# Natural-layout value projection of the dilated heads regrouped to 512 columns, front-end pipeline reordered, and scheduler timing margins added

A Trainium2 kernel in Tile, reviewed for correctness before it was run.

## The reference

~~~python
import math
import jax, jax.numpy as jnp
from jax import lax
import numpy as np
D_MODEL = 1024
BATCH = 1
SEQ = 1024
DEPTH = 1
HEAD_DIM = 64
DIL_GROUPS = ((128, 1), (512, 4), (2048, 16))
DIL_HEADS_PER_GROUP = 4
N_DIL_HEADS = DIL_HEADS_PER_GROUP * len(DIL_GROUPS)
N_SB_HEADS = 8
DIL_WIDTH = N_DIL_HEADS * HEAD_DIM
DIL_OUT_WIDTH = DIL_HEADS_PER_GROUP * HEAD_DIM
SB_WIDTH = N_SB_HEADS * HEAD_DIM
D_FF = 4 * D_MODEL
BLOCK = 128
RMS_EPS = 1e-6
NEG_INF = -1e30
IN_COLS = 3 * DIL_WIDTH + 3 * SB_WIDTH + 2 * D_MODEL
SPLITS = (DIL_WIDTH, 2 * DIL_WIDTH, 3 * DIL_WIDTH,
          3 * DIL_WIDTH + SB_WIDTH, 3 * DIL_WIDTH + 2 * SB_WIDTH, 3 * DIL_WIDTH + 3 * SB_WIDTH,
          3 * DIL_WIDTH + 3 * SB_WIDTH + D_MODEL)
kernel_name = "hybrid_dilated_stickbreaking_gated_block"
def rmsnorm(x, g):
    xf = x.astype(jnp.float32)
    y = xf * lax.rsqrt(jnp.mean(xf * xf, axis=-1, keepdims=True) + RMS_EPS)
    return (y * g.astype(jnp.float32)).astype(x.dtype)
def alibi_slopes(n):
    return jnp.exp2(-8.0 * jnp.arange(1, n + 1, dtype=jnp.float32) / n)
def dilated_window_group(q, k, v, slopes, window, dilation):
    b, s, h, dh = q.shape
    n_steps = window // dilation
    nb = -(-s // (dilation * BLOCK))
    sub_len = nb * BLOCK
    s_pad = sub_len * dilation
    def to_blocks(t):
        t = jnp.pad(t, ((0, 0), (0, s_pad - s), (0, 0), (0, 0)))
        t = t.reshape(b, sub_len, dilation, h, dh)
        t = t.transpose(0, 2, 3, 1, 4)
        return t.reshape(b, dilation, h, nb, BLOCK, dh)
    qb, kb, vb = to_blocks(q), to_blocks(k), to_blocks(v)
    def with_prev(t):
        prev = jnp.pad(t[:, :, :, :-1], ((0, 0), (0, 0), (0, 0), (1, 0), (0, 0), (0, 0)))
        return jnp.concatenate([prev, t], axis=4)
    kk, vv = with_prev(kb), with_prev(vb)
    scores = jnp.einsum('brhnqd,brhnkd->brhnqk', qb, kk).astype(jnp.float32) / math.sqrt(dh)
    qi = jnp.arange(BLOCK)[:, None]
    kj = jnp.arange(2 * BLOCK)[None, :]
    steps = qi + BLOCK - kj
    key_sub_idx = jnp.arange(nb)[:, None, None] * BLOCK + kj[None] - BLOCK
    valid = (steps >= 0) & (steps <= n_steps) & (key_sub_idx >= 0)
    bias = -slopes[:, None, None].astype(jnp.float32) * (steps * dilation).astype(jnp.float32)
    logits = scores + bias[None, None, :, None]
    logits = jnp.where(valid[None, None, None], logits, NEG_INF)
    lse = jax.nn.logsumexp(logits, axis=-1)
    p = jnp.exp(logits - lse[..., None])
    o = jnp.einsum('brhnqk,brhnkd->brhnqd', p.astype(v.dtype), vv)
    def from_blocks(t):
        extra = t.shape[5:]
        t = t.reshape((b, dilation, h, sub_len) + extra)
        t = jnp.moveaxis(t, 3, 1)
        t = t.reshape((b, s_pad, h) + extra)
        return t[:, :s]
    return from_blocks(o), from_blocks(lse)
def dilated_attention(q, k, v):
    b, s = q.shape[:2]
    slopes = alibi_slopes(N_DIL_HEADS)
    outs, lses = [], []
    for g, (window, dilation) in enumerate(DIL_GROUPS):
        sl = slice(g * DIL_HEADS_PER_GROUP, (g + 1) * DIL_HEADS_PER_GROUP)
        o, l = dilated_window_group(q[:, :, sl], k[:, :, sl], v[:, :, sl], slopes[sl], window, dilation)
        outs.append(o)
        lses.append(l)
    o_all = jnp.stack(outs, axis=0).astype(jnp.float32)
    w = jax.nn.softmax(jnp.stack(lses, axis=0), axis=0)
    out = jnp.sum(w[..., None] * o_all, axis=0).astype(q.dtype)
    return out.reshape(b, s, DIL_OUT_WIDTH)
def stick_breaking_attention(q, k, v):
    b, s, h, dh = q.shape
    nb = s // BLOCK
    scale = 1.0 / math.sqrt(dh)
    kt = k.transpose(0, 2, 1, 3)
    vt = v.transpose(0, 2, 1, 3)
    q_blocks = q.transpose(0, 2, 1, 3).reshape(b, h, nb, BLOCK, dh).transpose(2, 0, 1, 3, 4)
    key_pos = jnp.arange(s)
    def one_block(args):
        i, q_blk = args
        z = jnp.einsum('bhqd,bhkd->bhqk', q_blk, kt).astype(jnp.float32) * scale
        q_pos = i * BLOCK + jnp.arange(BLOCK)
        causal = key_pos[None, :] < q_pos[:, None]
        log_one_minus = jnp.where(causal, jax.nn.log_sigmoid(-z), 0.0)
        suffix = lax.cumsum(log_one_minus, axis=3, reverse=True) - log_one_minus
        log_a = jax.nn.log_sigmoid(z) + suffix
        a = jnp.where(causal, jnp.exp(log_a), 0.0)
        return jnp.einsum('bhqk,bhkd->bhqd', a.astype(vt.dtype), vt)
    o_blocks = lax.map(one_block, (jnp.arange(nb), q_blocks))
    return o_blocks.transpose(1, 0, 3, 2, 4).reshape(b, s, h * dh)
def setup_inputs(seed: int = 0) -> dict:
    key = jax.random.key(seed)
    ks = jax.random.split(key, 12)
    f32 = jnp.float32
    x = jax.random.normal(ks[0], (BATCH, SEQ, D_MODEL), f32)
    norm_mix_g = 1.0 + 0.02 * jax.random.normal(ks[1], (DEPTH, D_MODEL), f32)
    w_in = jax.random.normal(ks[2], (DEPTH, D_MODEL, IN_COLS), f32) * D_MODEL ** -0.5
    b_gate = 0.02 * jax.random.normal(ks[3], (DEPTH, 2 * D_MODEL), f32)
    w_up_dil = jax.random.normal(ks[4], (DEPTH, DIL_OUT_WIDTH, D_MODEL), f32) * DIL_OUT_WIDTH ** -0.5
    w_up_sb = jax.random.normal(ks[5], (DEPTH, SB_WIDTH, D_MODEL), f32) * SB_WIDTH ** -0.5
    w_out = jax.random.normal(ks[6], (DEPTH, D_MODEL, D_MODEL), f32) * D_MODEL ** -0.5
    norm_mlp_g = 1.0 + 0.02 * jax.random.normal(ks[7], (DEPTH, D_MODEL), f32)
    w_mlp_in = jax.random.normal(ks[8], (DEPTH, D_MODEL, D_FF), f32) * D_MODEL ** -0.5
    w_mlp_out = jax.random.normal(ks[9], (DEPTH, D_FF, D_MODEL), f32) * D_FF ** -0.5
    norm_final_g = 1.0 + 0.02 * jax.random.normal(ks[10], (D_MODEL,), f32)
    return {"x": x, "norm_mix_g": norm_mix_g, "w_in": w_in, "b_gate": b_gate,
            "w_up_dil": w_up_dil, "w_up_sb": w_up_sb, "w_out": w_out,
            "norm_mlp_g": norm_mlp_g, "w_mlp_in": w_mlp_in, "w_mlp_out": w_mlp_out,
            "norm_final_g": norm_final_g}
def reference(x, norm_mix_g, w_in, b_gate, w_up_dil, w_up_sb, w_out,
              norm_mlp_g, w_mlp_in, w_mlp_out, norm_final_g):
    b, s, _ = x.shape
    for layer in range(DEPTH):
        h = rmsnorm(x, norm_mix_g[layer])
        proj = h @ w_in[layer]
        q_a, k_a, v_a, q_b, k_b, v_b, gl_a, gl_b = jnp.split(proj, SPLITS, axis=-1)
        heads_a = lambda t: t.reshape(b, s, N_DIL_HEADS, HEAD_DIM)
        heads_b = lambda t: t.reshape(b, s, N_SB_HEADS, HEAD_DIM)
        o_a = dilated_attention(heads_a(q_a), heads_a(k_a), heads_a(v_a))
        o_b = stick_breaking_attention(heads_b(q_b), heads_b(k_b), heads_b(v_b))
        bg_a, bg_b = jnp.split(b_gate[layer], 2)
        g_a = jax.nn.sigmoid(gl_a + bg_a)
        g_b = jax.nn.sigmoid(gl_b + bg_b)
        merged = g_a * (o_a @ w_up_dil[layer]) + g_b * (o_b @ w_up_sb[layer])
        x = x + merged @ w_out[layer]
        h2 = rmsnorm(x, norm_mlp_g[layer])
        x = x + jnp.square(jax.nn.relu(h2 @ w_mlp_in[layer])) @ w_mlp_out[layer]
    return rmsnorm(x, norm_final_g)
_drawn_inputs = setup_inputs
def setup_inputs(seed=0):
    import zlib
    import numpy as np
    out = dict(_drawn_inputs(seed))
    spreads = {}
    factors = {'norm_mix_g': 5.111, 'b_gate': 8.0, 'norm_mlp_g': 3.287, 'norm_final_g': 2.914}
    for name, (base, spread) in spreads.items():
        noise = np.random.default_rng([zlib.crc32(name.encode()), seed]).standard_normal(out[name].shape)
        drawn = base * np.exp(spread * noise) if base else spread * noise
        out[name] = __import__('jax').numpy.asarray(drawn.astype(out[name].dtype))
    for name, factor in factors.items():
        out[name] = (out[name] * factor).astype(out[name].dtype)
    return out
~~~

## The kernel before

This version passed the check below.

Parts that the change does not touch are left out, as marked.

~~~python
import math
from contextlib import ExitStack
import numpy as np
import concourse.bass as bass
import concourse.tile as tile
from concourse import mybir
from concourse._compat import with_exitstack
F32 = mybir.dt.float32
F32R = mybir.dt.float32r
AF = mybir.ActivationFunctionType
ALU = mybir.AluOpType
AX = mybir.AxisListType
S = 1024
D = 1024
DFF = 4096
HD = 64
EPS = 1e-6
BIG = 1e30
NSLOT = 102
TICK = 10240 / 3
WARM = 3060
NEAR = 20e3
NX = 3
NWARM = 9
NQ = 3
HE = 'ddd'
SE = 'dp'
HSLACK = 40000.0
RAW = 2
NLOAD = 35e3
NSUM = 25e3
NPART = 20e3
PA = 'p'
PL = "d"
MC = 0
OPE = "pd"
HPE = (0, 0)
DPE = "d"
WC = 'pd'
JE = "d"
VLE = 'd'
WLE = 'dddp'
DSE = "d"
SLE = "d"
VDE = "p"
CBE = "d"
SBP = "dddddddd"
G0 = 4
GW = 8
GT = 8
LW = False
LT = True
SLACK = 14000.0
BANK = 3500.0
WINDOW = {'pe': 60000.0, 'act': 45000.0, 'dve': 50000.0, 'pool': 55000.0, 'sync': 25000.0}
WSB = {'pe': 60000.0, 'act': 50000.0, 'dve': 60000.0, 'pool': 55000.0, 'sync': 60000.0}
WMLP = {'pe': 45000.0, 'act': 15000.0, 'dve': 40000.0, 'pool': 30000.0, 'sync': 40000.0}
ORDER = "d0:1111 d1:2121 d2:2121 d3:2121 d4:2121 d5:2121 sb w s0:1313 s1:1313 s2:1313 s3:2222"
FILL = "D0 D1 D2 G0 D3 G1 D4 D5 G2 S0 V3 G3 S1 G4 S2 V4 G5 S3 G6 G7 U0 U1 U2 U7 U3 U5 U6 U4"
COMB = {(1, 0): (0, 0), (1, 1): (1, 0), (2, 0): (0, 1), (2, 1): (1, 1)}
CSLACK = 40000.0
NE = 4
FIRST = 2
STEPS = (1, 3, 4, 5, 6)
EARLY = (5, 6, 7, 7, 7)
CHUNKS = (4, 4, 4, 4)
class Plan:
    def __init__(self, window):
        self.ops = []
        self.window = window
        self.last = {}
        self.pos = 0.0
        self.near = {}
        self.slack = SLACK
    def engine(self, eng, name):
        plan = self
        class Proxy:
            def __getattr__(self, method):
                fn = getattr(eng, method)
                def call(*args, **kw):
                    plan.record(name, method, fn, args, kw)
                return call
        return Proxy()
    @staticmethod
    def region(ap):
# ... lines 86 to 90 left out
        off = ap.offset
        if getattr(t, "tag_meta", None) is not None and bass.MemoryType.DRAM not in str(t.space):
            p0, n = ap.start_partition(), dims[0][1]
            lo = hi = off % row
# ... lines 95 to 154 left out
    @staticmethod
    def latency(src, dst, transpose, dma):
        if dma:
            return 910.0
# ... lines 159 to 201 left out
    TABLE = {"Exp": 1, "Sigmoid": 2, "Sqrt": 3}
    def issue(self):
# ... lines 204 to 230 left out
        for i in range(n - 1, -1, -1):
            o = ops[i]
            if o[0] == "pe":
                due[i] = o[8] - o[5]
                continue
            d = o[8] + o[14]
            for x in succ[i]:
                d = min(d, due[x] - self.latency(o[0], ops[x][0], ops[x][1].__name__ == "transpose", o[9]))
            for j in o[4]:
                if ops[j][0] == "pe" and "rb" not in ops[j][7][0].name:
                    d = min(d, ops[j][8] + BANK)
            due[i] = d - o[5] - (2000.0 if o[9] else 0.0)
        free = dict(cap)
        live = set()
        ready, heads = {}, {}
        for i in range(n):
            if need[i] == 0:
                heapq.heappush(ready.setdefault(ops[i][0], []), (due[i], i))
        idle = {e: True for e in sorted(set(o[0] for o in ops))}
        for e in idle:
            ready.setdefault(e, [])
        events = []
        t = 0.0
        started = [False] * n
# ... lines 255 to 260 left out
        def can(i):
            new = {}
            for x in ops[i][7]:
                if x.name in users and x.name not in live:
                    new[x.tag] = new.get(x.tag, 0) + 1
            for tag, c in new.items():
# ... lines 267 to 269 left out
        while len(order) < n:
# ... lines 271 to 273 left out
            for e in idle:
                if not idle[e]:
                    continue
                lst = ready[e]
                skipped = []
                pick = None
                while lst:
                    i = heapq.heappop(lst)[1]
                    if ops[i][8] - ops[head][8] > ops[i][12]:
                        skipped.append(i)
                        continue
                    if can(i) and not (ops[i][11] and t < port):
                        pick = i
                        break
                    skipped.append(i)
                for s in skipped:
                    heapq.heappush(lst, (due[s], s))
                if pick is None:
                    continue
                o = ops[pick]
                for x in o[7]:
                    if x.name in users and x.name not in live:
                        live.add(x.name)
                        free[x.tag] -= 1
                        used[x.tag][head:span[x.name][0]] += 1
                started[pick] = True
                order.append(pick)
                idle[e] = False
                moved = True
                end = t + o[5]
                if o[10] and o[10] != table:
                    table = o[10]
                    end += 1283.0
                if e == "pe":
                    if ham.get(int(t / TICK) - 1, 0.0) < WARM:
                        end += o[5]
                    if t > last_pe + 1.0:
                        end += 55.0
                    last_pe = end
                    x0 = t
                    while x0 < end:
                        k = int(x0 / TICK + 1e-9)
                        x1 = min(end, (k + 1) * TICK)
                        ham[k] = ham.get(k, 0.0) + o[13] * (x1 - x0) / (end - t)
                        x0 = x1
                if o[11]:
                    port = end
                heapq.heappush(events, (end, seq, "free", pick))
                if o[9]:
                    dma = max(end + 650.0, dma) + o[9] / 360.0
                    end = dma
                heapq.heappush(events, (end + 90.0, seq + 1, "done", pick))
                for x in succ[pick]:
                    heapq.heappush(events, (end + self.latency(e, ops[x][0], ops[x][1].__name__ == "transpose", o[9]),
                                            seq + 2, "seen", x))
                seq += 3
            if moved:
                continue
            if not events:
                raise RuntimeError(f"no instruction can start: {ops[head][0]} {head} of {n}")
            t, _, kind, v = heapq.heappop(events)
            batch = [(kind, v)]
            while events and events[0][0] <= t:
                batch.append(heapq.heappop(events)[2:])
            for kind, v in batch:
                if kind == "free":
                    idle[ops[v][0]] = True
                    continue
                if kind == "done":
                    for x in ops[v][7]:
                        if x.name in users:
                            users[x.name] -= 1
# ... lines 346 to 348 left out
                if kind == "seen":
                    need[v] -= 1
                    if need[v] == 0:
                        heapq.heappush(ready[ops[v][0]], (due[v], v))
        self.span = t
        for i in order:
            o = ops[i]
            o[1](*o[2], **o[3])
@with_exitstack
def hybrid_block(ctx, tc, xT, w_t, w_vn, w_up, w_o, w_mi, w_mo, gains, bgate, out):
    nc = tc.nc
    cst = ctx.enter_context(tc.tile_pool(name="cst", bufs=1))
    U = ctx.enter_context(tc.tile_pool(name="U", bufs=NSLOT))
    small = ctx.enter_context(tc.tile_pool(name="small", bufs=1))
    dram = ctx.enter_context(tc.tile_pool(name="dram", bufs=1, space=bass.MemoryType.DRAM))
    tiny = ctx.enter_context(tc.tile_pool(name="tiny", bufs=4))
    PS = bass.MemoryType.PSUM
    psc = ctx.enter_context(tc.tile_pool(name="psc", bufs=8, space=PS))
    def u2(name, dt=F32R):
        return U.tile([128, 512], dt, name=name, tag="u")
    def f(ap):
        return ap.bitcast(F32)
    def mm_tile(name):
        return psc.tile([128, 512], F32, name=name, tag="sc")
    def bank():
        return psc.tile([128, 512], F32, name="bank", tag="sc")
    ident = cst.tile([128, 128], F32, name="ident")
    ones = cst.tile([128, 1], F32, name="ones")
    gsb = cst.tile([128, 3, 8], F32, name="gsb")
    bg = cst.tile([128, 16], F32, name="bg")
    zero1 = cst.tile([128, 1], F32, name="zero1")
    eps = cst.tile([128, 1], F32, name="eps")
    idle = cst.tile([128, 128], F32, name="idle")
    plan = Plan(WINDOW)
    act, dve, pool, pe = (plan.engine(nc.scalar, "act"), plan.engine(nc.vector, "dve"),
                          plan.engine(nc.gpsimd, "pool"), plan.engine(nc.tensor, "pe"))
    sync = plan.engine(nc.sync, "sync")
    def halve(t):
        hi, lo = u2("hi"), u2("lo")
        act.activation(hi, t, AF.Copy)
        dve.tensor_sub(lo, t, f(hi))
        return hi, lo
    def weight(src, kts, name, n=128, e="d"):
        step = 512 // n
        res = []
        for k0 in range(0, kts, step):
            kk = min(step, kts - k0)
            raw, hi, lo = (U.tile([128, kk, n], dt, name=name, tag="u", padded_shape=[128, step, n])
                           for dt in (F32, F32R, F32R))
            sync.dma_start(raw, src[:, k0:k0 + kk])
            act.activation(hi, raw, AF.Copy)
            eng(e).tensor_sub(lo, raw, f(hi))
            res += [(hi[:, k], lo[:, k]) for k in range(kk)]
# ... lines 402 to 410 left out
    def eng(x):
        return pool if x == "p" else dve
    def halve_w(t, eng=None):
        hi, lo = (block(t.shape[1], F32R) for _ in range(2))
        act.activation(hi, t, AF.Copy)
        (eng or dve).tensor_sub(lo, t, f(hi))
        return hi, lo
    def block(n, dt=F32):
        return U.tile([128, n, 128], dt, name="ws", tag="u", padded_shape=[128, 4, 128])
    def load_blocks(srcs):
# ... lines 421 to 425 left out
        return res
    def lefts(a11, a12, a21, a22, m=None, eng=None):
        s1, s2, s3, s4 = (block(a11.shape[1]) for _ in range(4))
        e = eng or dve
# ... lines 430 to 435 left out
        return m[0], m[1], ms4, m22, ms1, ms2, ms3
    def product(bank, am, bm, first):
        n = len(bm)
        for i in range(n):
            hi, lo = am[0][:, i], am[1][:, i]
            pe.matmul(bank, hi, bm[i][0], start=first and i == 0, stop=False, skip_group_check=True)
            pe.matmul(bank, hi, bm[i][1], start=False, stop=False, skip_group_check=True)
            pe.matmul(bank, lo, bm[i][0], start=False, stop=i == n - 1, skip_group_check=True)
    def keep(src):
        t = u2("pk", F32)
        act.activation(t, src, AF.Copy)
        return t
    def split(src, name):
        hi = u2(name + "h")
        lo = u2(name + "l")
        act.activation(hi, src, AF.Copy)
        dve.tensor_sub(lo, src, f(hi))
        return hi, lo
    def squares(nt, count, group, last=False):
        one = mm_tile("ss")
        calls, accs = [], []
        def add(x):
# ... lines 458 to 464 left out
            calls.append(x)
            if len(calls) % group and len(calls) < count and not (last and len(calls) == count - 1):
                return
            for t in range(n):
# ... lines 469 to 472 left out
    def rstd(one, nt):
        sm = tiny.tile([128, 3, 4], F32, name="sm", tag="sm")[:, :, 0:nt]
        ms, y, t = sm[:, 0], sm[:, 1], sm[:, 2]
        act.activation(y, one[:, 0:nt], AF.Sqrt, scale=1.0 / D, bias=eps)
        dve.tensor_scalar(ms, one[:, 0:nt], 1.0 / D, EPS, op0=ALU.mult, op1=ALU.add)
        dve.reciprocal(y, y)
        dve.scalar_tensor_tensor(t, y, -0.5, ms, op0=ALU.mult, op1=ALU.mult)
        dve.tensor_mul(t, t, y)
        dve.scalar_tensor_tensor(y, t, 1.5, y, op0=ALU.add, op1=ALU.mult)
        rb = psc.tile([128, 512], F32, name="rb", tag="sc")[:, 0:128 * nt]
        for i in range(nt):
            pe.matmul(rb[:, 128 * i:128 * i + 128], y[:, i:i + 1].to_broadcast([128, 128]), ident,
                      start=True, stop=True)
        return rb, y
    vdr = [dram.tile([S, 256], F32, name=f"vdr{i}") for i in range(NX)]
    def vnat_product(w, hq):
        ps = mm_tile("vps")
        for k in range(8):
            for j in range(2):
                hi, lo = (x[:, 128 * j:128 * j + 128] for x in hq[k])
                pj = ps[:, 256 * j:256 * j + 256]
                pe.matmul(pj, hi, w[k][0], start=k == 0 and j == 0, stop=False, skip_group_check=True)
                pe.matmul(pj, hi, w[k][1], start=False, stop=False, skip_group_check=True)
                pe.matmul(pj, lo, w[k][0], start=False, stop=k == 7, skip_group_check=True)
        return ps
    def vnat_store(i, t2, ps, scale=None):
        vt = u2("vt", F32)
        if scale is None:
            act.activation(vt, ps, AF.Copy)
        else:
            for j in range(2):
                act.activation(vt[:, 256 * j:256 * j + 256], ps[:, 256 * j:256 * j + 256], AF.Copy,
                               scale=scale[:, j:j + 1])
        pool.dma_start(vdr[i][256 * t2:256 * t2 + 256].rearrange("(j p) d -> p j d", j=2),
                       vt.rearrange("p (j d) -> p j d", j=2))
    dve.memset(idle, 0.0)
    ps = mm_tile("idle")
    for _ in range(NWARM):
        pe.matmul(ps[:, 0:128], idle, idle, start=True, stop=True)
    pool.memset(ident, 0.0)
    pool.affine_select(ident, ident, pattern=[[-1, 128]], compare_op=ALU.not_equal, fill=1.0, base=0,
                       channel_multiplier=1)
    pool.memset(ones, 1.0)
    pool.memset(zero1, 0.0)
    pool.memset(eps, EPS)
    sync.dma_start(gsb, gains)
    h = [[(u2("hh"), u2("hl")) for _ in range(8 if c == 0 else 4)] for c in range(2)]
    ht = [[(u2("hh"), u2("hl")) for _ in range(4)] for _ in range(4)]
    wv = [[] for _ in range(NX)]
    def wv_part(i, kp):
        wv[i].extend(weight(w_vn[i, kp // 2][:, 2 * (kp % 2):2 * (kp % 2) + 2], 2, "wv", n=256))
    normed, later = [], []
    for q in range(4):
        xs, hq = [], []
        for kp in range(4):
            xt = u2("xt", F32).rearrange("p (k t) -> p k t", k=2)
            sync.dma_start(xt, xT[2 * kp:2 * kp + 2, :, 256 * q:256 * q + 256].rearrange("k p t -> p k t"))
            xs.append(xt)
            if q >= RAW:
                continue
            hi, lo = (u2("hx").rearrange("p (k t) -> p k t", k=2) for _ in range(2))
            for j in range(2):
                g = gsb[:, 0, 2 * kp + j:2 * kp + j + 1]
                act.activation(hi[:, j], xs[kp][:, j], AF.Copy, scale=g)
                dve.scalar_tensor_tensor(lo[:, j], xs[kp][:, j], g, f(hi[:, j]), op0=ALU.mult, op1=ALU.subtract)
                hq.append((hi[:, j], lo[:, j]))
            if q == 0:
                wv_part(0, kp)
        if q < RAW:
            first = vnat_product(wv[0], hq)
        ssq, add = squares(2, 4, G0)
        for kp in range(4):
            add(xs[kp].rearrange("p k t -> p (k t)"))
        rs, y = rstd(ssq, 2)
        if q == 0:
            sync.dma_start(bg, bgate)
        if q < RAW:
            for i in range(NQ):
                if q == 0 and i:
                    for kp in range(4):
                        wv_part(i, kp)
                vnat_store(i, q, vnat_product(wv[i], hq) if i else first, y)
        o = 256 * (q % 2)
        ns = []
        for kp in range(4):
            t = u2("n", F32).rearrange("p (k t) -> p k t", k=2)
            ns.append(t)
            if q > 1 and q >= RAW and kp < 2:
                hi, lo = (u2("hx").rearrange("p (k t) -> p k t", k=2) for _ in range(2))
            for j in range(2):
                k = 2 * kp + j
                dve.scalar_tensor_tensor(t[:, j], xs[kp][:, j], gsb[:, 0, k:k + 1], rs, op0=ALU.mult, op1=ALU.mult)
                if q > 1 and kp < 2 and q < RAW:
                    continue
                if q > 1 and kp < 2:
                    dst = hi[:, j], lo[:, j]
                else:
                    dst = tuple(x[:, o:o + 256] for x in h[q // 2][k % (8 if q < 2 else 4)])
                act.activation(dst[0], t[:, j], AF.Copy)
                eng(SE[j]).tensor_sub(dst[1], t[:, j], f(dst[0]))
                if q >= RAW:
                    hq.append(dst)
        normed.append(ns)
        later.append(hq if q >= RAW else [tuple(x[:, o:o + 256] for x in hk) for hk in h[0]])
        if q > 1:
            plan.slack = HSLACK
            for kp in range(2):
                b11, b21, b12, b22 = normed[q - 2][kp], normed[q - 2][kp + 2], ns[kp], ns[kp + 2]
                t1, t2, t3, t4 = (u2("n", F32).rearrange("p (k t) -> p k t", k=2) for _ in range(4))
                for d, x, y in ((t1, b12, b11), (t2, b22, t1), (t3, b22, b12), (t4, b21, t2)):
                    eng(HE[1]).tensor_sub(d, x, y)
                for m, t in ((1, t2), (2, t3), (0, t1), (3, t4)):
                    for j in range(2):
                        hi, lo = (x[:, o:o + 256] for x in ht[m][2 * kp + j])
                        act.activation(hi, t[:, j], AF.Copy)
                        eng(HE[2]).tensor_sub(lo, t[:, j], f(hi))
            plan.slack = SLACK
        if q >= RAW:
            for i in range(NQ):
                vnat_store(i, q, vnat_product(wv[i], hq))
    for i in range(NQ, NX):
        for kp in range(4):
            wv_part(i, kp)
        for q in range(4):
            vnat_store(i, q, vnat_product(wv[i], later[q]))
    hx_op = [h[0][0:4], h[0][4:8], h[1], ht[3], ht[0], ht[1], ht[2]]
    steps, steps2 = (u2(n, F32) for n in ("steps", "steps2"))
    iot = U.tile([128, 512], mybir.dt.int32, name="iot", tag="u")
    pool.iota(iot[:, 0:256], pattern=[[-1, 256]], base=128, channel_multiplier=1)
    for i in range(2):
        m = steps[:, 256 * i:256 * i + 256]
        dve.tensor_copy(m, iot[:, 0:256])
        pool.affine_select(m, m, pattern=[[-1, 256]], compare_op=ALU.is_ge, fill=BIG, base=128, channel_multiplier=1)
        pool.affine_select(m, m, pattern=[[1, 256]], compare_op=ALU.is_ge, fill=BIG, base=0, channel_multiplier=-1)
    for i in range(4):
        m = steps2[:, 128 * i:128 * i + 128]
        dve.tensor_copy(m, iot[:, 128:256])
        pool.affine_select(m, m, pattern=[[-1, 128]], compare_op=ALU.is_ge, fill=BIG, base=0, channel_multiplier=1)
        pool.affine_select(m[:, 0:64], m[:, 0:64], pattern=[[0, 64]], compare_op=ALU.is_ge, fill=BIG, base=63,
                           channel_multiplier=-1)
    def seven(tiles, sink):
        plan.near = {"sync": NLOAD}
        a11, a12, a21, a22 = load_blocks([w_t[t][:, 4 * j:4 * j + 4] for t in tiles for j in range(2)])
        plan.near = {}
        b0, b1 = (mm_tile("bank") for _ in range(2))
        pa, pl = eng(PA), eng(PL)
        def near_w(t):
            plan.near = {"act": NPART, "dve": NPART, "pool": NPART}
            res = halve_w(t, pl)
            plan.near = {}
            return res
        product(b0, near_w(a11), hx_op[0], True)
# ... lines 625 to 629 left out
        s1, s2, s3, s4 = (block(4) for _ in range(4))
        plan.near = {"pool": NSUM, "dve": NSUM}
        pa.tensor_add(s1, a21, a22)
        pa.tensor_sub(s2, s1, a11)
        pa.tensor_sub(s3, a11, a21)
        pa.tensor_sub(s4, a12, s2)
        plan.near = {}
        product(b0, near_w(s2), hx_op[5], False)
        b21 = keep(b0)
        b2 = mm_tile("bank")
        product(b2, near_w(s3), hx_op[6], True)
        yield
# ... lines 642 to 652 left out
    gdr = dram.tile([16, 2, 128, 512], F32, name="gdr")
# ... lines 654 to 657 left out
    def gate_pair(n):
        return seven((30 + 2 * n, 31 + 2 * n), lambda i, c, src: gate_sink(2 * n + i, c, src))
    def new_vs():
        return [U.tile([128, 2, 2, 128], F32R, name="vs", tag="u") for _ in range(4)]
    def vs_split(vs, q, r):
        act.activation(vs[q][:, :, :, 0:64], r, AF.Copy)
        eng(VLE).tensor_sub(vs[q][:, :, :, 64:128], r, f(vs[q][:, :, :, 0:64]))
    def vs_load(i, c0, g):
        vs = new_vs()
        raws = []
        for half in range(2):
            raw = U.tile([128, 4, 128], F32, name="vraw", tag="u")
            src = vdr[i][:, c0:c0 + 128]
            if g == 0:
                pool.dma_start(raw, src.rearrange("(b u) d -> u b d", u=128)[:, 4 * half:4 * half + 4])
            elif g == 1:
                v = src.rearrange("(n u r) d -> u r n d", n=2, r=4)
                for r in range(2):
                    pool.dma_start(raw[:, 2 * r:2 * r + 2], v[:, 2 * half + r])
            else:
                v = src.rearrange("(u c s) d -> s u c d", c=8, s=2)
                for s in range(2):
                    pool.dma_start(raw[64 * s:64 * s + 64], v[s, :, 4 * half:4 * half + 4])
            raws.append(raw)
        for q4 in range(4):
            vs_split(vs, q4, raws[q4 // 2][:, 2 * (q4 % 2):2 * (q4 % 2) + 2].rearrange("p b (h d) -> p b h d", h=2))
        return vs
    def nat_src(ps, g):
        if g == 0:
# ... lines 687 to 690 left out
    def perm_dst(tiles, g, c):
        if g == 0:
            return [(tiles[c], slice(None))]
        if g == 1:
            return [(tiles[i].rearrange("p (r n u) -> p r n u", r=2, n=2)[:, :, c], slice(2 * i, 2 * i + 2))
                    for i in range(2)]
        return [(tiles[i].rearrange("p (r u) -> p r u", r=8)[:, :, 32 * c:32 * c + 32], slice(8 * i, 8 * i + 8))
                for i in range(2)]
    vt = {}
    def v_pair(n, g):
        for i in range(2):
            vt[n, i] = [None] * 2
        def sink(i, c, src):
            v = vt[n, i]
            if g:
                for t in range(2):
                    v[t] = v[t] or u2("vt", F32)
                for dst, sl in perm_dst(v, g, c):
                    act.activation(dst, nat_src(src, g)[:, sl], AF.Copy)
            else:
                v[c] = keep(src) if bass.MemoryType.PSUM in str(src.tensor.space) else src
        first = 12 + 2 * n if n < 3 else 20 + 2 * n
        return seven((first, first + 1), sink)
    def vs_turn(n, i, steps):
        v, vs = vt.pop((n, i)), new_vs()
        if steps:
            d = [u2("vd", F32) for _ in range(2)]
# ... lines 718 to 722 left out
        for c in range(2):
            tr = psc.tile([128, 512], F32, name="vtr", tag="sc")
# ... lines 725 to 727 left out
            for q in range(2):
                vs_split(vs, 2 * c + q, r[:, 2 * q:2 * q + 2])
        return vs
    pdr = dram.tile([10, 2, 2, 2, 128, 512], F32, name="pdr")
    def qk_pair(pair, tq, tk, g):
        part = [[[None] * 2 for _ in range(2)] for _ in range(2)]
        seen = [0, 0]
        def store(i, t):
            for j in range(2):
                sync.dma_start(pdr[pair, i, j, t], f(part[i][j][t]))
        def sink(i, c, ps):
# ... lines 739 to 741 left out
            src = nat_src(ps, g)
            e = eng(DSE if bass.MemoryType.PSUM not in str(ps.tensor.space) else "d")
            his, los = (perm_dst(part[i][j], g, c) for j in range(2))
            for (dst, sl), _ in zip(his, los):
                if i:
                    act.activation(dst, src[:, sl] if g else src, AF.Copy)
                else:
                    act.activation(dst, src[:, sl] if g else src, AF.Copy, scale=-0.125)
# ... lines 750 to 787 left out
    udil = dram.tile([3, 2, 2, 128, 512], F32, name="udil")
    stat = small.tile([128, 2, 96], F32, name="stat")
    def dil_head(g, slot, qk, vs, ut, dense):
# ... lines 791 to 795 left out
        for c in range(2):
            es = {}
            for bk in range(2 if g < 2 else 1):
                sc = psc.tile([128, 512], F32, name="sc", tag="sc")
# ... lines 800 to 852 left out
            po = psc.tile([128, 512], F32, name="po", tag="sc")
            first = True
            for bi, bank in enumerate(banks):
                tr = psc.tile([128, 512], F32, name="tr", tag="sc")
# ... lines 857 to 890 left out
    odr = dram.tile([2, 4, 128, 512], F32, name="odr")
# ... lines 892 to 895 left out
    def sb_front(c, qk, at):
        def step(qi):
# ... lines 898 to 900 left out
            for kc in range(nch):
                n = min(512, nk - 512 * kc)
                sc = psc.tile([128, 512], F32, name="sc", tag="sc")
# ... lines 904 to 919 left out
    def sb_back(pr, hd, c, vs, at):
        nkb = 4 * c + 4
        po = psc.tile([128, 512], F32, name="po", tag="sc")
        def step(kb):
            q0 = max(0, kb - 4 * c)
            tr = psc.tile([128, 512], F32, name="tr", tag="sc")
# ... lines 926 to 944 left out
    sdr = dram.tile([2, 3, 4, 8, 128], F32, name="sdr")
    wdr = dram.tile([3, 4, 8, 128], F32, name="wdr")
    def weights():
        st_ps = psc.tile([128, 512], F32, name="stps", tag="sc")
# ... lines 949 to 979 left out
        for g in range(3):
            dve.tensor_mul(ee[g], ee[g], dt)
            sync.dma_start(wdr[g].rearrange("s b u -> (s b) u"), ee[g])
    oa = [[None] * 2 for _ in range(2)]
    def combine(pr, n):
        plan.slack = CSLACK
        acc = None
        for g in range(3):
            x, wb = u2("ut", F32), u2("wb", F32)
# ... lines 989 to 995 left out
            else:
                acc = x
        plan.slack = SLACK
        oa[n][pr] = acc
    og = [None, None]
    ga = [[None] * 8 for _ in range(2)]
    def gated(ps, i, j, c):
        gt = u2("gl", F32)
# ... lines 1004 to 1007 left out
    def up(j):
        w = weight(w_up[j][:, 0:2], 2, "wu", e=WLE[1])
        for c in range(2):
            og[c] = og[c] or [split(t, "oo") for t in oa[c]]
# ... lines 1012 to 1021 left out
    def fill_step():
        while queue and (queue[0][0][0] != "U" or all(oa[0] + oa[1])):
            if next(queue[0][1], queue) is None:
                return
            queue.pop(0)
# ... lines 1027 to 1032 left out
    for item in ORDER.split():
        kind, n = item[0], [int(x) for x in item[1:].split(":")[0] if x.isdigit()]
        if item == "sb":
            plan.window = WSB
        elif kind == "x":
            while queue and queue[0][0] != item[1:]:
                fill_step()
        elif kind == "w":
            weights()
        elif kind == "c":
            combine(*n)
        elif kind == "d":
            n = n[0]
            g = n // 2
            drain(f"V{g}")
            drain(f"D{n}")
            vs = vs_load(g, 128 * (n % 2), g) if g < NX else vs_turn(g, n % 2, False)
            steps_at = item.split(":")[1]
            ut = [u2("ut", F32) for _ in range(2)]
            for hd in range(2):
                def dense(c):
                    for _ in range(int(steps_at[2 * hd + c])):
                        fill_step()
                qk, load = head(n, hd)
                for t in range(2):
                    load(t)
                dil_head(g, 2 * (n % 2) + hd, qk, vs, ut, dense)
            for c in range(2):
                sync.dma_start(udil[g, n % 2, c], ut[c])
# ... lines 1062 to 1064 left out
    LASTP = halves[-1][0]
    def front(i):
        pr, hd, c, _ = halves[i]
        if pr not in ready:
            drain(f"V{3 + pr // 2}")
            drain(f"S{pr}")
            ready[pr] = vs_turn(3 + pr // 2, pr % 2, True)
        if (pr, hd) not in heads:
            heads[pr, hd] = head(6 + pr, hd)
        qk, load = heads[pr, hd]
# ... lines 1075 to 1093 left out
    while queue:
        fill_step()
    plan.window = WMLP
    mg = [[None] * 8 for _ in range(2)]
    oo = [[None] * 4 for _ in range(2)]
    for pr in sorted(range(4), key=lambda i: i == LASTP):
        for c in range(2):
# ... lines 1101 to 1103 left out
            oo[c][pr] = split(t, "oo")
    wu = [None] * 8
    for c, j in [(c, j) for c in range(2) for j in range(8)] if MC else [(c, j) for j in range(8) for c in range(2)]:
        if c == 0:
            wu[j] = weight(w_up[j][:, 2:6], 4, "wu", e=WLE[2])
        ps = bank()
        proj(ps, wu[j], oo[c])
# ... lines 1111 to 1113 left out
    xdr = dram.tile([2, 8, 128, 512], F32, name="xdr")
    udr = dram.tile([16, 7, 128, 512], F32, name="udr")
    wo = [None] * 8
    x1 = [[None] * 8 for _ in range(2)]
    h2 = [u2("h2n", F32) for _ in range(8)]
    hm = [None] * 7
    def finish(t):
        act.activation(t, t, AF.Relu)
        act.activation(t, t, AF.Square)
    def hidden_first(p):
        m = [halve_w(t) for t in load_blocks([w_mi[2 * p, :, 0:4], w_mi[2 * p, :, 4:8]])]
        return m, bank(), mm_tile("bank")
    def hidden_11(m, b0, b1):
        product(b0, m[0], hm[0], True)
# ... lines 1128 to 1201 left out
    for c, o, n in ((0, 0, 512), (1, 0, 256), (1, 256, 256)):
# ... lines 1203 to 1247 left out
        for _ in operands(b12, b22, cs, eng(OPE[1])):
            pass
    def hidden_pair(p, last, early=None):
        srcs = [w_mi[2 * p + i, :, 4 * j:4 * j + 4] for i in range(2) for j in range(2)]
        blocks = load_blocks(srcs)
# ... lines 1253 to 1327 left out
    def down_end(p0, n):
        bm = rights(p0, n)
        def result(c, o, n, rs):
            for k in range(8):
                if k % (512 // n) == 0:
                    y = u2("y", F32).rearrange("p (k t) -> p k t", t=n)
                dve.scalar_tensor_tensor(y[:, k % (512 // n)], x1[c][k][:, o:o + n], gsb[:, 2, k:k + 1], rs,
                                         op0=ALU.mult, op1=ALU.mult)
                if (k + 1) % (512 // n) == 0:
# ... lines 1337 to 1339 left out
        for dp in range(4):
# ... lines 1341 to 1345 left out
            dve.tensor_sub(s4, a12, s2)
            b0, b1, b2 = bank(), mm_tile("bank"), bank()
            x11, x21, x22 = x1[0][2 * dp], x1[0][2 * dp + 1], x1[1][2 * dp + 1]
            product(b0, halve_w(a11), bm[0], True)
# ... lines 1350 to 1363 left out
        for o in (0, 256):
            ssq, add = squares(2, 8, GT, LT)
            cs = slice(o, o + 256)
            for i, m in enumerate((4, 2)):
                for dp in range(4):
                    b0 = left[dp][0][:, cs]
                    product(b0, am[dp][i], [(hi[:, cs], lo[:, cs]) for hi, lo in bm[m]], False)
                    x = x1[1][2 * dp + 1 - i][:, cs]
                    gain(x, b0)
                    add(x)
            rs = rstd(ssq, 2)[0]
            result(*todo)
            todo = (1, o, 256, rs)
        result(*todo)
    at = 0
    for n in CHUNKS:
        (down_end if at + n == 16 else down_chunk)(at, n)
        at += n
    with tc.manual_schedule():
        plan.issue()
def layouts(x, norm_mix_g, w_in, b_gate, w_up_dil, w_up_sb, w_out, norm_mlp_g, w_mlp_in, w_mlp_out, norm_final_g):
    c = np.ascontiguousarray
    a = lambda t: np.asarray(t)
    w_in = a(w_in)[0]
    w_t = c(w_in.reshape(8, 128, 46, 128).transpose(2, 1, 0, 3))
    vn = np.concatenate([w_in[:, 1536:2304], w_in[:, 3328:3840]], axis=1)
    w_vn = c(vn.reshape(2, 4, 128, 5, 256).transpose(3, 0, 2, 1, 4))
    up = np.concatenate([a(w_up_dil)[0], a(w_up_sb)[0]], axis=0)
    w_up = c(up.reshape(6, 128, 8, 128).transpose(2, 1, 0, 3))
    w_o = c(a(w_out)[0].reshape(8, 128, 8, 128).transpose(2, 1, 0, 3))
    w_mi = c(a(w_mlp_in)[0].reshape(8, 128, 32, 128).transpose(2, 1, 0, 3))
    w_mo = c(a(w_mlp_out)[0].reshape(16, 2, 128, 4, 2, 128).transpose(3, 2, 4, 1, 0, 5))
    gains = np.stack([a(norm_mix_g)[0], a(norm_mlp_g)[0], a(norm_final_g)])
    gains = c(gains.reshape(3, 8, 128).transpose(2, 0, 1))
    bgate = c(a(b_gate)[0].reshape(16, 128).T)
    xT = c(a(x)[0].T).reshape(8, 128, S)
    return [("xT", xT), ("w_t", w_t), ("w_vn", w_vn), ("w_up", w_up), ("w_o", w_o), ("w_mi", w_mi),
            ("w_mo", w_mo), ("gains", gains), ("bgate", bgate)]
def kernel(**inputs):
# ... lines 1403 to 1406 left out
    for name, arr in layouts(**inputs):
        arrays[f"in_{name}_dram"] = arr
        args.append(nc.dram_tensor(f"in_{name}_dram", arr.shape, mybir.dt.from_np(arr.dtype),
                                   kind="ExternalInput").ap())
    args.append(nc.dram_tensor("out_0_dram", (8, 128, S), F32, kind="ExternalOutput").ap())
# ... lines 1412 to 1414 left out
    o = r.results[0]["out_0_dram"]
    return np.ascontiguousarray(o.reshape(D, S).T).reshape(1, S, D)
~~~

## The change

The value projection for dilation groups 0 and 1 now runs as one product with a 512-column moving operand per 128-token block. Group 2 keeps the 256-column form, and all three groups write one `[S, 768]` DRAM tile. The front end is split into `arrive`, `values` and `normal`, so the next token quarter is loaded and its sum of squares started before the current quarter is normalised. The list scheduler also assumes 10 percent longer instructions off the tensor engine and 100 ns later visibility of ACT, DVE and Pool results, to give an order that tolerates timing error.

~~~diff
--- before.py
+++ after.py
@@ -14,16 +14,16 @@
 D = 1024
 DFF = 4096
 HD = 64
 EPS = 1e-6
+MARGIN = 1.1
+LATE = 100.0
 BIG = 1e30
 NSLOT = 102
 TICK = 10240 / 3
 WARM = 3060
 NEAR = 20e3
-NX = 3
 NWARM = 9
-NQ = 3
 HE = 'ddd'
 SE = 'dp'
 HSLACK = 40000.0
 RAW = 2
@@ -299,9 +299,9 @@
                 started[pick] = True
                 order.append(pick)
                 idle[e] = False
                 moved = True
-                end = t + o[5]
+                end = t + o[5] * (1.0 if e == "pe" else MARGIN)
                 if o[10] and o[10] != table:
                     table = o[10]
                     end += 1283.0
                 if e == "pe":
@@ -322,10 +322,11 @@
                 if o[9]:
                     dma = max(end + 650.0, dma) + o[9] / 360.0
                     end = dma
                 heapq.heappush(events, (end + 90.0, seq + 1, "done", pick))
+                late = LATE if e in ("act", "dve", "pool") else 0.0
                 for x in succ[pick]:
-                    heapq.heappush(events, (end + self.latency(e, ops[x][0], ops[x][1].__name__ == "transpose", o[9]),
+                    heapq.heappush(events, (end + late + self.latency(e, ops[x][0], ops[x][1].__name__ == "transpose", o[9]),
                                             seq + 2, "seen", x))
                 seq += 3
             if moved:
                 continue
@@ -483,9 +484,9 @@
         for i in range(nt):
             pe.matmul(rb[:, 128 * i:128 * i + 128], y[:, i:i + 1].to_broadcast([128, 128]), ident,
                       start=True, stop=True)
         return rb, y
-    vdr = [dram.tile([S, 256], F32, name=f"vdr{i}") for i in range(NX)]
+    vdr = dram.tile([S, 768], F32, name="vdr")
     def vnat_product(w, hq):
         ps = mm_tile("vps")
         for k in range(8):
             for j in range(2):
@@ -494,18 +495,31 @@
                 pe.matmul(pj, hi, w[k][0], start=k == 0 and j == 0, stop=False, skip_group_check=True)
                 pe.matmul(pj, hi, w[k][1], start=False, stop=False, skip_group_check=True)
                 pe.matmul(pj, lo, w[k][0], start=False, stop=k == 7, skip_group_check=True)
         return ps
-    def vnat_store(i, t2, ps, scale=None):
+    def vnat_store(t2, ps, scale=None):
         vt = u2("vt", F32)
-        if scale is None:
-            act.activation(vt, ps, AF.Copy)
-        else:
+        for j in range(2):
+            if scale is None and j:
+                continue
+            cs = slice(256 * j, 256 * j + 256) if scale is not None else slice(0, 512)
+            act.activation(vt[:, cs], ps[:, cs], AF.Copy, **({} if scale is None else {"scale": scale[:, j:j + 1]}))
+        pool.dma_start(vdr[256 * t2:256 * t2 + 256, 512:768].rearrange("(j p) d -> p j d", j=2),
+                       vt.rearrange("p (j d) -> p j d", j=2))
+    def vnat_two(hq):
+        ps = [mm_tile("vps") for _ in range(2)]
+        for k in range(8):
             for j in range(2):
-                act.activation(vt[:, 256 * j:256 * j + 256], ps[:, 256 * j:256 * j + 256], AF.Copy,
-                               scale=scale[:, j:j + 1])
-        pool.dma_start(vdr[i][256 * t2:256 * t2 + 256].rearrange("(j p) d -> p j d", j=2),
-                       vt.rearrange("p (j d) -> p j d", j=2))
+                hi, lo = (x[:, 128 * j:128 * j + 128] for x in hq[k])
+                pe.matmul(ps[j], hi, wv2[k][0], start=k == 0, stop=False)
+                pe.matmul(ps[j], hi, wv2[k][1], start=False, stop=False)
+                pe.matmul(ps[j], lo, wv2[k][0], start=False, stop=k == 7)
+        return ps
+    def vnat_two_store(t2, ps, scale=None):
+        for j in range(2):
+            vt = u2("vt", F32)
+            act.activation(vt, ps[j], AF.Copy, **({} if scale is None else {"scale": scale[:, j:j + 1]}))
+            pool.dma_start(vdr[256 * t2 + 128 * j:256 * t2 + 128 * j + 128, 0:512], vt)
     dve.memset(idle, 0.0)
     ps = mm_tile("idle")
     for _ in range(NWARM):
         pe.matmul(ps[:, 0:128], idle, idle, start=True, stop=True)
@@ -517,13 +531,13 @@
     pool.memset(eps, EPS)
     sync.dma_start(gsb, gains)
     h = [[(u2("hh"), u2("hl")) for _ in range(8 if c == 0 else 4)] for c in range(2)]
     ht = [[(u2("hh"), u2("hl")) for _ in range(4)] for _ in range(4)]
-    wv = [[] for _ in range(NX)]
-    def wv_part(i, kp):
-        wv[i].extend(weight(w_vn[i, kp // 2][:, 2 * (kp % 2):2 * (kp % 2) + 2], 2, "wv", n=256))
-    normed, later = [], []
-    for q in range(4):
+    wv2, wv1 = [], []
+    def wv_part(kp):
+        wv1.extend(weight(w_vn[2 * kp:2 * kp + 2, :, 512:768].rearrange("k p d -> p k d"), 2, "wv", n=256))
+    normed = []
+    def arrive(q):
         xs, hq = [], []
         for kp in range(4):
             xt = u2("xt", F32).rearrange("p (k t) -> p k t", k=2)
             sync.dma_start(xt, xT[2 * kp:2 * kp + 2, :, 256 * q:256 * q + 256].rearrange("k p t -> p k t"))
@@ -536,25 +550,26 @@
                 act.activation(hi[:, j], xs[kp][:, j], AF.Copy, scale=g)
                 dve.scalar_tensor_tensor(lo[:, j], xs[kp][:, j], g, f(hi[:, j]), op0=ALU.mult, op1=ALU.subtract)
                 hq.append((hi[:, j], lo[:, j]))
             if q == 0:
-                wv_part(0, kp)
-        if q < RAW:
-            first = vnat_product(wv[0], hq)
+                wv2.extend(weight(w_vn[2 * kp:2 * kp + 2, :, 0:512].rearrange("k p d -> p k d"), 2, "wv", n=512))
+        ps = vnat_two(hq) if q < RAW else None
         ssq, add = squares(2, 4, G0)
         for kp in range(4):
             add(xs[kp].rearrange("p k t -> p (k t)"))
         rs, y = rstd(ssq, 2)
+        return xs, hq, rs, y, ps
+    def values(q, hq, ps, y=None):
+        vnat_two_store(q, ps, y)
         if q == 0:
             sync.dma_start(bg, bgate)
-        if q < RAW:
-            for i in range(NQ):
-                if q == 0 and i:
-                    for kp in range(4):
-                        wv_part(i, kp)
-                vnat_store(i, q, vnat_product(wv[i], hq) if i else first, y)
+            for kp in range(4):
+                wv_part(kp)
+        vnat_store(q, vnat_product(wv1, hq), y)
+    def normal(q, xs, hq, rs):
         o = 256 * (q % 2)
         ns = []
+        plan.slack = HSLACK if q < RAW else SLACK
         for kp in range(4):
             t = u2("n", F32).rearrange("p (k t) -> p k t", k=2)
             ns.append(t)
             if q > 1 and q >= RAW and kp < 2:
@@ -572,9 +587,9 @@
                 eng(SE[j]).tensor_sub(dst[1], t[:, j], f(dst[0]))
                 if q >= RAW:
                     hq.append(dst)
         normed.append(ns)
-        later.append(hq if q >= RAW else [tuple(x[:, o:o + 256] for x in hk) for hk in h[0]])
+        plan.slack = SLACK
         if q > 1:
             plan.slack = HSLACK
             for kp in range(2):
                 b11, b21, b12, b22 = normed[q - 2][kp], normed[q - 2][kp + 2], ns[kp], ns[kp + 2]
@@ -586,16 +601,17 @@
                         hi, lo = (x[:, o:o + 256] for x in ht[m][2 * kp + j])
                         act.activation(hi, t[:, j], AF.Copy)
                         eng(HE[2]).tensor_sub(lo, t[:, j], f(hi))
             plan.slack = SLACK
+    here = arrive(0)
+    for q in range(4):
+        xs, hq, rs, y, ps = here
+        if q < RAW:
+            values(q, hq, ps, y)
+        here = arrive(q + 1) if q < 3 else None
+        normal(q, xs, hq, rs)
         if q >= RAW:
-            for i in range(NQ):
-                vnat_store(i, q, vnat_product(wv[i], hq))
-    for i in range(NQ, NX):
-        for kp in range(4):
-            wv_part(i, kp)
-        for q in range(4):
-            vnat_store(i, q, vnat_product(wv[i], later[q]))
+            values(q, hq, vnat_two(hq))
     hx_op = [h[0][0:4], h[0][4:8], h[1], ht[3], ht[0], ht[1], ht[2]]
     steps, steps2 = (u2(n, F32) for n in ("steps", "steps2"))
     iot = U.tile([128, 512], mybir.dt.int32, name="iot", tag="u")
     pool.iota(iot[:, 0:256], pattern=[[-1, 256]], base=128, channel_multiplier=1)
@@ -666,9 +682,9 @@
         vs = new_vs()
         raws = []
         for half in range(2):
             raw = U.tile([128, 4, 128], F32, name="vraw", tag="u")
-            src = vdr[i][:, c0:c0 + 128]
+            src = vdr[:, 256 * i + c0:256 * i + c0 + 128]
             if g == 0:
                 pool.dma_start(raw, src.rearrange("(b u) d -> u b d", u=128)[:, 4 * half:4 * half + 4])
             elif g == 1:
                 v = src.rearrange("(n u r) d -> u r n d", n=2, r=4)
@@ -1045,9 +1061,9 @@
             n = n[0]
             g = n // 2
             drain(f"V{g}")
             drain(f"D{n}")
-            vs = vs_load(g, 128 * (n % 2), g) if g < NX else vs_turn(g, n % 2, False)
+            vs = vs_load(g, 128 * (n % 2), g)
             steps_at = item.split(":")[1]
             ut = [u2("ut", F32) for _ in range(2)]
             for hd in range(2):
                 def dense(c):
@@ -1385,10 +1401,9 @@
     c = np.ascontiguousarray
     a = lambda t: np.asarray(t)
     w_in = a(w_in)[0]
     w_t = c(w_in.reshape(8, 128, 46, 128).transpose(2, 1, 0, 3))
-    vn = np.concatenate([w_in[:, 1536:2304], w_in[:, 3328:3840]], axis=1)
-    w_vn = c(vn.reshape(2, 4, 128, 5, 256).transpose(3, 0, 2, 1, 4))
+    w_vn = c(w_in[:, 1536:2304].reshape(8, 128, 768))
     up = np.concatenate([a(w_up_dil)[0], a(w_up_sb)[0]], axis=0)
     w_up = c(up.reshape(6, 128, 8, 128).transpose(2, 1, 0, 3))
     w_o = c(a(w_out)[0].reshape(8, 128, 8, 128).transpose(2, 1, 0, 3))
     w_mi = c(a(w_mlp_in)[0].reshape(8, 128, 32, 128).transpose(2, 1, 0, 3))
~~~

## The check

The check is the build for the chip, then a run in the instruction-level simulator with its race detector on. The run must end, and the outputs must be finite and agree with the reference within bounds. The ways it can end:

A. it passes
B. a data race: two accesses to the same memory (SBUF, PSUM or DRAM) that nothing orders, a PSUM bank conflict among them
C. a semaphore race: a wait that different increments can meet, or an increment or clear that is not ordered with a wait and can change what the wait sees
D. deadlock or hang: instructions wait on each other for ever, whether the build finds the cycle, the simulator stops, or the run times out
E. NaN or inf turns up in an output or on the way
F. wrong values: finite, but they differ from the reference by more than the check allows
G. a read of memory that was never written or still holds another tile's data, or an access out of bounds
H. the build refuses the kernel: no space, an operand or instruction that the hardware rules do not allow, or a check of the builder such as low-precision accumulation
I. the chip stops the program with an error

## The review, before the run

**Weights and layout.** `w_vn = c(w_in[:, 1536:2304].reshape(8, 128, 768))` holds feature 128k+p at `[k, p]`. The old indexing reached k = 4·(kp//2) + 2·(kp%2) + {0,1}, which is 2kp + {0,1}, and the new slice `w_vn[2 * kp:2 * kp + 2]` matches it. With n=512, `weight` uses step 1 and makes two `[128, 1, 512]` pieces per kp, so `wv2` ends with eight entries in k order. With n=256, step 2 gives `wv1` eight entries. Both lists are filled before first use: `wv2` inside `arrive(0)`, `wv1` in `values(0)` before `vnat_product(wv1, hq)`.

**PSUM.** `vnat_two` gives each j its own full bank. It starts at `k == 0` and stops on the last `lo` matmul of k = 7, so the two groups never share a zero region. 512 fp32 columns fill exactly one bank. `vnat_product` still opens its bank only at `k == 0 and j == 0`. Its j=1 matmul waits on the same operand writes and has a later due time, so the clear still comes first. Bank demand in code order is small: during `arrive(1)` there are `rs` of quarter 0, two `vps`, and `ss` or `rb`, which is 4 of 8.

**SBUF slots (102).** Loading one quarter ahead is the change most able to exhaust the pool.
- Start of `normal(2)`: h[0] 16, `wv` 24, `normed` 8, two quarters of `xs` 8, total 56.
- After its first loop: 56 + 4 `n` + 4 `hx` + 8 h[1] − 4 `xs` = 68.
- Each kp of the difference stage adds 16 `ht` tiles. The four temporaries are offset by the freed `n` tiles. The count goes 68 → 80 → 92, with a peak near 93.
- `values(2)` frees the `hx` tiles, leaving 88. `normal(3)` reaches about 94.

The total stays under 102 in code order. The head instruction can therefore always obtain its slots eventually, and `no instruction can start` should not be raised. The `sm` tiles also fit: four front-end quarters against `bufs=4`.

**DRAM tile `vdr`.** This deserves the least trust. Three separate tiles became one with interleaved columns, so row blocks of columns 0:512 and 512:768 overlap as flat intervals without sharing bytes. A tracker based on intervals only adds ordering, always forward in code order, so no cycle forms. An exact tracker sees disjoint writes.

The writes cover rows 256·q + 128·j, columns 0:512, and rows 256·q..+256, columns 512:768, for q = 0..3. That is the whole tile. `vs_load` reads columns `256 * i + c0` to +128, at most 768. The rearranges depend only on rows, and the row stride becomes 768. Writers and readers are Pool DMAs on a tracked tile, so completion waits are generated between them.

**Values and scaling.** For q < 2, `hq` is unnormalised, and `scale[:, j:j+1]` applies the per-token rstd exactly as before. For q ≥ 2, `normal` appends the normalised pairs to the same `hq` list before `values(q, hq, vnat_two(hq))`, with y None. The accumulation order over k and over hi/lo is unchanged, so numerics match the earlier version.

**Scheduler.** `MARGIN` and `LATE` alter only simulated event times. A "seen" event is still pushed for every successor, and the "done" events that release slots are unchanged. The emitted order is still topological, so in-order queues cannot wait on each other through data dependencies alone. Semaphores are still generated from the emitted order.

**Names.** `NX`, `NQ`, and the front end's `first` and `later` have no remaining use in the shown code. `vs_load(g, ...)` is called only for g = 0..2. `rs` and `y` travel through the `here` tuple, and `rs` of quarter q stays live across `arrive(q + 1)`, as counted above.

Remaining doubt lies in the hidden parts of `region` and `can`, and in any left-out use of a removed name.

Chances: A 0.90, B 0.02, C 0.01, D 0.025, E 0.005, F 0.015, G 0.01, H 0.01, I 0.005.

Forecast: A

## The result

The version passed the check. It also gave the right result on a Trainium2 chip.

## Which parts matter

Each of these was run through the same check:

- the change without its part at lines 303 to 327 (from `end = t + o[5]`) of the kernel before: passed the check

## Why

**The three value groups.** `w_vn = c(w_in[:, 1536:2304].reshape(8, 128, 768))` puts feature 128k+p at `[k, p]`. The slice `w_vn[2 * kp:2 * kp + 2, :, 0:512]` is cut by `weight` into two one-step pieces, because `step = 512 // n` is 1. Four calls therefore fill `wv2` with eight entries in k order. The 256-column slices give one two-step piece per call and fill `wv1` with eight entries too, and `wv_part(kp)` runs before `vnat_product(wv1, hq)`. Had that product come first, `w[k]` would have indexed an empty list.

**PSUM.** In `vnat_two` each j has its own `mm_tile`, and `start=k == 0` opens both. A 512-column fp32 output fills one bank, so neither start can clear the other group's bits. Carrying over the old flag, `k == 0 and j == 0`, would have left the second bank without a clear. Its sum could then have been added to whatever an earlier use of that bank left.

`vnat_product` still packs two halves into one bank, and there the single start is the right form. Its start matmul and the first j=1 matmul read slices of the same written operands. The code of that function is unchanged from the version that passed.

**DRAM.** `vdr` is one `[S, 768]` tile. `vnat_two_store` writes rows `256 * t2 + 128 * j` to +128, columns 0:512. `vnat_store` writes 256 rows, columns 512:768. Over q = 0..3 this covers every byte once.

The reader is `src = vdr[:, 256 * i + c0:256 * i + c0 + 128]`, with i = 0..2 and `c0` 0 or 128, so the last column read is 767. Dropping `256 * i` would have given every group the values of group 0, finite and wrong. The stores and loads are all Pool DMAs on a tracked tile, so the reads wait for the writes.

**Which operand the product sees.** For q < 2, `hq` holds x times gain, and the store applies `scale[:, j:j + 1]`. For q ≥ 2, `arrive` returns an empty list, and `normal` appends the normalised pairs to that same list. `values(q, hq, vnat_two(hq))` follows with y left at None. Calling `values` before `normal` for these quarters would have indexed an empty list.

**Loading one quarter ahead.** In code order, PSUM use during `arrive(1)` is four of eight banks. The front end's SBUF use peaks near 94 of 102 slots, during `normal(3)`. The four `sm` tiles of the front end fit `bufs=4`. `rs` of quarter q stays live until `normal(q)`, and the bank count includes it.

**Scheduler numbers.** `MARGIN` and `LATE` directly move only simulated times: those in the event heap, `port` and `dma`. Every successor still gets a "seen" event, so an instruction is emitted only after all its predecessors. The "done" events that count a tile's users down are still pushed when a user is emitted; the lines that then return the slot are not printed, and the change does not touch them. The run without the part at lines 303 to 327 also passed, so the pass does not depend on these two numbers.

**Not settled.** That is the only part that was left out in a run. The regrouped product, the merged DRAM tile, the reordered quarters and the new `plan.slack` setting in `normal` were not run apart. Most of the dependence tracking, from `region` on, and the last lines of `can` are omitted, so the slot argument is a count in code order and not a proof about the emitted order. How much margin the pool had in the order actually emitted was not run.

## On a chip

The version also gave the right result on a Trainium2 chip, so the main question a simulator pass leaves open is answered for that run. By the PSUM page of the Trainium skill, a group whose accumulate bits are wrongly cleared or left set can get wrong numbers with no error from the chip, so there only a comparison with a reference, as was made here, would show it. Whether `MARGIN` and `LATE` match the chip's real timing is shown by nothing here.

## The review in hindsight

The forecast was right. The deciding steps were the index match, "which is 2kp + {0,1}, and the new slice `w_vn[2 * kp:2 * kp + 2]` matches it", the bank argument for `vnat_two`, and the row and column cover of `vdr`. Together they closed the ways in which a regrouped projection most easily gives wrong values or unwritten reads. The scheduler step, "alter only simulated event times", agrees with the run that left that part out and passed.

Two steps were weaker than their wording. "The total stays under 102 in code order" counts tiles in the order of the code, while the plan emits out of order and limits itself through `can`, so the conclusion about `no instruction can start` rests on a function whose final test is not printed. "has a later due time, so the clear still comes first" infers the meaning of `o[8]` from its use. A further ground was that `vnat_product` is unchanged from a version that passed, though the planned order around it is new. Neither affected the letter.

## What to carry to other kernels

When a product is regrouped into wider outputs, recheck the start flag for each bank. By the PSUM page of the Trainium skill, a matmul with the start flag clears the written bits of the whole bank on the partition quadrants it writes, so two groups open at once in the same bank and quadrants cannot both use it. Check that such groups have a single start, issued first there, and disjoint columns, and that groups in two banks have one start each, unless (trn2 only) a VectorE memset of the region to 0 comes first and no matmul has the start flag. When a change mixes a data regrouping with scheduler cost numbers, judge the two apart: here the version passed with the cost numbers and without them.
